# A change to a kernel

A Trainium2 kernel in Tile. Each change is traced through the code before it is run; then its result is given, and at the end why.

## The inputs

From the reference program:

~~~python
D_MODEL = 1024
BATCH = 1
SEQ = 256
DEPTH = 1
DEC_BATCH = 1
DEC_SEQ = 2048
PAST_LEN = 512
GRID_W = 64
N_HEADS = 4
HEAD_DIM = 64
V_DIM = 2 * HEAD_DIM
ATTN_WIDTH = N_HEADS * V_DIM
QK_WIDTH = N_HEADS * 2 * HEAD_DIM
N_FOUR_GROUPS = 4
FOUR_GROUP = 128
FOUR_WIDTH = N_FOUR_GROUPS * FOUR_GROUP
PROJ_WIDTH = 2 * QK_WIDTH + ATTN_WIDTH + FOUR_WIDTH
MIX_WIDTH = ATTN_WIDTH + FOUR_WIDTH
D_FF = 4 * D_MODEL
ROPE_BASE = 10000.0
ROPE_AXIS_DIM = HEAD_DIM // 2
Q_BLOCK = 128
EPS = 1e-6
kernel_name = "hybrid_diffattn_fnet_prefix_dit_step"
_drawn_inputs = setup_inputs
def setup_inputs(seed: int = 0) -> dict:
    key = jax.random.key(seed)
    ks = jax.random.split(key, 24)
    f32 = jnp.float32
    nrm = lambda k, shape, s: (jax.random.normal(k, shape, f32) * s)
    return {
        'x_prompt': nrm(ks[0], (BATCH, SEQ, D_MODEL), 1.0),
        'x_sample': nrm(ks[1], (DEC_BATCH, DEC_SEQ, D_MODEL), 1.0),
        'c': nrm(ks[2], (DEC_BATCH, D_MODEL), 1.0),
        'cache_k': nrm(ks[3], (DEC_BATCH, DEPTH, PAST_LEN, N_HEADS, 2, HEAD_DIM), 1.0),
        'cache_v': nrm(ks[4], (DEC_BATCH, DEPTH, PAST_LEN, N_HEADS, V_DIM), 1.0),
        'c_ctx': nrm(ks[5], (D_MODEL,), 1.0),
        'w_mod': nrm(ks[6], (DEPTH, D_MODEL, 6 * D_MODEL), 0.5 * D_MODEL ** -0.5),
        'b_mod': nrm(ks[7], (DEPTH, 6 * D_MODEL), 0.02),
        'norm1_g': 1.0 + nrm(ks[8], (DEPTH, D_MODEL), 0.02),
        'w_in': nrm(ks[9], (DEPTH, D_MODEL, PROJ_WIDTH), D_MODEL ** -0.5),
        'q_norm_g': 1.0 + nrm(ks[10], (DEPTH, HEAD_DIM), 0.02),
        'k_norm_g': 1.0 + nrm(ks[11], (DEPTH, HEAD_DIM), 0.02),
        'lambda_q1': nrm(ks[12], (DEPTH, HEAD_DIM), 0.1),
        'lambda_k1': nrm(ks[13], (DEPTH, HEAD_DIM), 0.1),
        'lambda_q2': nrm(ks[14], (DEPTH, HEAD_DIM), 0.1),
        'lambda_k2': nrm(ks[15], (DEPTH, HEAD_DIM), 0.1),
        'subln_g': 1.0 + nrm(ks[16], (DEPTH, V_DIM), 0.02),
        'w_four': nrm(ks[17], (DEPTH, N_FOUR_GROUPS, FOUR_GROUP, FOUR_GROUP), FOUR_GROUP ** -0.5),
        'w_out': nrm(ks[18], (DEPTH, MIX_WIDTH, D_MODEL), MIX_WIDTH ** -0.5),
        'norm2_g': 1.0 + nrm(ks[19], (DEPTH, D_MODEL), 0.02),
        'w1': nrm(ks[20], (DEPTH, D_MODEL, D_FF), D_MODEL ** -0.5),
        'w2': nrm(ks[21], (DEPTH, D_FF, D_MODEL), D_FF ** -0.5),
    }
def setup_inputs(seed=0):
    import zlib
    import numpy as np
    out = dict(_drawn_inputs(seed))
    spreads = {}
    factors = {'cache_k': 4.783,
     'cache_v': 4.024,
     'norm1_g': 3.117,
     'q_norm_g': 8.0,
     'k_norm_g': 2.759,
     'lambda_q1': 8.0,
     'lambda_k1': 3.667,
     'lambda_q2': 64.0,
     'lambda_k2': 8.0,
     'subln_g': 23.943,
     'norm2_g': 6.17}
    for name, (base, spread) in spreads.items():
        noise = np.random.default_rng([zlib.crc32(name.encode()), seed]).standard_normal(out[name].shape)
        drawn = base * np.exp(spread * noise) if base else spread * noise
        out[name] = __import__('jax').numpy.asarray(drawn.astype(out[name].dtype))
    for name, factor in factors.items():
        out[name] = (out[name] * factor).astype(out[name].dtype)
    return out
~~~

## The kernel

This version passes the check below. Parts that the changes do not touch are left out, as marked.

~~~python
import functools
import math
from contextlib import ExitStack
import numpy as np
import concourse.bass as bass
import concourse.tile as tile
from concourse import mybir
from concourse.masks import make_identity
F32 = mybir.dt.float32
F32R = mybir.dt.float32r
AF = mybir.ActivationFunctionType
ALU = mybir.AluOpType
# ... lines 13 to 15 left out
P = 128
D = 1024
KD = D // P
NP = 256
NS = 2048
NT = NP + NS
PAST = 512
H = 4
# ... lines 24 to 27 left out
TSTEP, AVS = 5.2, 6
FULL = (4, 14)
PSCALE = 512 / math.sqrt(256 * 128)
def f32(ap):
    return ap.bitcast(F32)
def body(tc, a, out):
    nc = tc.nc
    ctx = ExitStack()
    with ctx:
        const = ctx.enter_context(tc.tile_pool(name="const", bufs=1))
        dram = ctx.enter_context(tc.tile_pool(name="dram", bufs=1, space=DRAM))
        def cst(name, shape, dt=F32):
            return const.tile(shape, dt, tag=name, name=name)
        def scratch(name, shape):
            return dram.tile(shape, F32, tag=name, name=name)
        fp, fs = scratch("fp", [NP, 512]), scratch("fs", [NS // 2, 512])
        fsum, fdif, frev = (scratch(x, [NS // 2, 512]) for x in ("fsum", "fdif", "frev"))
        vs = scratch("vs", [NS, 512])
        NK = (PAST + NS, NP)
# ... lines 47 to 53 stand in the diff
        gates = [scratch(f"gate{n}", [2, D]) for n in range(2)]
        hop = [[scratch(f"hd{p}_{b}", [P, 4, 384]) for b in range(3)] for p in range(8)]
        tsum = [scratch(f"tsum{k}", [P, 3, 512]) for k in range(16)]
        sop = [[scratch(f"sd{p}_{b}", [P, 16, 384]) for b in range(3)] for p in range(8)]
        ident = cst("ident", [P, P])
        make_identity(nc, ident)
        mhalf = cst("mhalf", [P, 16])
        nc.vector.memset(mhalf, -0.5)
        ones = cst("ones", [P, 1])
        nc.vector.memset(ones, 1.0)
        modc = cst("modc", [P, 48, 2])
        scale1 = cst("scale1", [P, KD, 2])
        scale2 = cst("scale2", [P, KD, 2])
        cols = cst("cols", [P, P])
# ... lines 68 to 74 left out
        def mm3(ps, lh, ll, rh, rl, first, last):
            nc.tensor.matmul(ps, lh, rh, start=first, stop=False)
            nc.tensor.matmul(ps, lh, rl, start=False, stop=False)
            nc.tensor.matmul(ps, ll, rh, start=False, stop=last)
# ... lines 79 to 88 left out
        def setup_cond(pool, pps, rows):
            e = pool.tile([16, P], F32, tag="t2", name="e", bufs=6)
            nc.scalar.activation(e, rows[0:16, :], AF.Exp, scale=-1.0)
# ... lines 92 to 95 left out
            nc.tensor.transpose(pr, rows, ident)
            nc.vector.tensor_copy(cols, pr)
            nc.vector.tensor_scalar_mul(cols[:, 96:97], cols[:, 96:97], 1.0 - LAM_INIT)
        GN = []
        def load_gains(pool):
            shift(pool, 64, "p")
            GN.extend(pool.tile([P, P], F32, tag=f"{x}g", name=f"{x}g", bufs=1) for x in "qk")
            qg, kg = GN
            for t, n in ((qg, "q_norm_g"), (kg, "k_norm_g")):
                nc.gpsimd.dma_start(t[:, 0:64], a[n].partition_broadcast(P).rearrange("p o d -> p (o d)"))
            lq = pool.tile([P, 512], F32, tag="ff", name="lq", bufs=4)[:, 0:256].rearrange("p (n d) -> p n d", d=64)
            for i, n in enumerate(("lambda_q1", "lambda_q2", "lambda_k1", "lambda_k2")):
                nc.gpsimd.dma_start(lq[:, i, :], a[n].partition_broadcast(P).rearrange("p o d -> p (o d)"))
# ... lines 109 to 128 left out
        def mod_bias(gi, pm):
            b = cols[:, 32 + gi * 4:32 + gi * 4 + 4].unsqueeze(2).to_broadcast([P, 4, 2])
            nc.vector.tensor_add(modc[:, gi * 4:gi * 4 + 4, :], pm, b)
        def mod_group(t2, pps, gi, w):
            pr = pps.tile([P, 512], F32, tag="pg", name=f"pr{gi}")
            for k in range(KD):
                nc.tensor.matmul(pr[0:2, :], cols[:, k:k + 9:8], w[k // 2][:, k % 2, :], start=(k == 0), stop=(k == KD - 1))
            r = t2(f"mr{gi}")
            nc.scalar.copy(r[0:2, :], pr[0:2, :])
            pm = pps.tile([P, 4, 2], F32, tag="pm", name=f"pm{gi}")
            for j in range(4):
                nc.tensor.transpose(pm[:, j, :], r[0:2, j * P:(j + 1) * P], ident[0:2, 0:2])
            mod_bias(gi, pm)
        def mod_group_v(t2, sums, gi, w):
            for s in range(2):
                acc = t2(f"macc{gi}_{s}")
                for k in range(KD):
                    wk, sc = w[k // 2][:, k % 2, :], cols[:, 8 * s + k:8 * s + k + 1]
                    if k == 0:
                        nc.vector.tensor_scalar_mul(acc, wk, sc)
                    else:
                        nc.vector.scalar_tensor_tensor(acc, wk, sc, acc, op0=ALU.mult, op1=ALU.add)
                nc.vector.tensor_reduce(sums[:, gi % 4, s, :], acc.rearrange("p (c i) -> p c i", i=32), axis=AX.X, op=ALU.add,
                                        apply_transpose=True)
        FIN = {}
        def quads(t2, nm):
            z = t2(nm)[:, 0:224]
            nc.gpsimd.memset(z, 0.0)
            nc.gpsimd.tensor_add(z[:, 96:128], ident[:, 0:32], ident[:, 32:64])
            for q in (2, 3):
                nc.gpsimd.tensor_add(z[:, 96:128], z[:, 96:128], ident[:, 32 * q:32 * q + 32])
            return z
        def mod_sums(t2, pps, sums, gi):
            z = quads(t2, f"quad{gi}")
            FIN[gi] = pm = pps.tile([P, 4, 2, 4], F32, tag="pm", name=f"pm{gi}")
            for q in range(4):
                nc.tensor.matmul(pm, z[:, 96 - 32 * q:224 - 32 * q], sums[:, :, :, q::4], start=(q == 0), stop=(q == 3))
        def mod_finish(gi):
            nc.vector.tensor_add(modc[:, gi * 4:gi * 4 + 16, :].rearrange("p (g j) s -> p g j s", j=4),
                                 FIN.pop(gi).rearrange("p g s j -> p g j s"),
                                 cols[:, 32 + gi * 4:48 + gi * 4].rearrange("p (g j) -> p g j", j=4).unsqueeze(3).to_broadcast([P, 4, 4, 2]))
        def gate_store(t2, pps, n):
            c0 = (16, 40)[n]
            pr = pps.tile([P, 512], F32, tag="pg", name=f"pgate{n}")
            gr = t2(f"gr{n}")
            nc.tensor.transpose(pr[0:16, 0:P], modc[:, c0:c0 + 8, :].rearrange("p k s -> p (k s)"), ident)
            nc.scalar.copy(gr[0:16, 0:P], pr[0:16, 0:P])
            for s in range(2):
                nc.scalar.dma_start(gates[n][s].rearrange("(k p) -> k p", p=P), gr[s:16:2, 0:P])
        def gate_load(dst, n, s):
            nc.sync.dma_start(dst, gates[n][s:s + 1, :].partition_broadcast(P).rearrange("p o d -> p (o d)"))
        def mk_scale(dst, c0, gcol):
            nc.vector.tensor_scalar_add(dst, modc[:, c0:c0 + KD, :], 1.0)
            nc.vector.tensor_mul(dst, dst, cols[:, gcol:gcol + KD].unsqueeze(2).to_broadcast([P, KD, 2]))
        NRS = []
        def norm_sq(pool, xt, nm):
            junk = pool.tile([P, D], mybir.dt.bfloat16, tag="nsq", name=f"nsq{nm}", bufs=1)
            ss = pool.tile([P, 1], F32, tag="nss", name=f"nss{nm}")
            nc.scalar.activation(junk, xt, AF.Square, accum_out=ss)
            nc.vector.tensor_scalar(ss, ss, 1.0 / D, EPS, op0=ALU.mult, op1=ALU.add)
            rs = pool.tile([P, 1], F32, tag="nrs", name=f"nrs{nm}")
            pow_mhalf(rs, ss, 1)
            NRS.append(rs)
        def norm_scale(xt, dst=None):
            nc.vector.tensor_scalar_mul(xt if dst is None else dst, xt, NRS.pop())
        def norm(pool, xt, nm, dst=None):
            norm_sq(pool, xt, nm)
            norm_scale(xt, dst)
        def mod_T(pool, pps, xn, scale, shift0, s, nm, bufs=1):
            hT = pool.tile([P, KD, P], F32, tag="hT", name=f"hT{nm}", bufs=bufs)
            for b in range(2):
                pt = pps.tile([P, 4, P], F32, tag="pt", name=f"pt{nm}_{b}")
                for j in range(4):
                    k = b * 4 + j
                    nc.tensor.transpose(pt[:, j, :], xn[:, k * P:(k + 1) * P], ident)
                for j in range(4):
                    k = b * 4 + j
                    nc.scalar.activation(hT[:, k, :], pt[:, j, :], AF.Identity,
                                         bias=modc[:, shift0 + k, s:s + 1], scale=scale[:, k, s:s + 1])
            return hT
        right = ExitStack()
        with ExitStack() as c1:
            p1 = c1.enter_context(tc.tile_pool(name="p1", bufs=2))
            wp = c1.enter_context(tc.tile_pool(name="p1w", bufs=1))
            pp = c1.enter_context(tc.tile_pool(name="p1p", bufs=2, space=PSUM))
            pps = c1.enter_context(tc.tile_pool(name="p0p", bufs=1, space=PSUM))
            N1 = NT // P
# ... lines 216 to 218 left out
            def t2r(nm):
                return po.tile([P, 512], F32R, tag="t2r", name=nm, bufs=6)
            X, HH, PJ, RS, QK = {}, {}, {}, {}, {}
            def load(i):
                X[i] = p1.tile([P, D], F32, tag="x", name=f"x{i}")
# ... lines 224 to 233 left out
            def proj(i, g):
                ps = pp.tile([P, 512], F32, tag="pj", name=f"pj{i}_{g}", bufs=4)
                hh, hl = HH[i]
                for k in range(KD):
                    mm3(ps, hh[:, k, :], hl[:, k, :], wh[g][k], wl[g][k], k == 0, k == KD - 1)
                PJ[i, g] = ps
            def squares(i, m):
                if m == 0:
                    RS[i] = (p1.tile([P, 16], F32, tag="qss", name=f"qss{i}"), p1.tile([P, 16], F32, tag="qrs", name=f"qrs{i}"))
                ss, rs = RS[i]
                sq = t2(f"sq{i}_{m}")
                nc.scalar.activation(sq, PJ[i, m], AF.Square)
                nc.vector.tensor_reduce(ss[:, m * 8:m * 8 + 8], sq.rearrange("p (g d) -> p g d", d=64), axis=AX.X, op=ALU.add)
                c = slice(m * 8, m * 8 + 8)
                nc.vector.tensor_scalar(ss[:, c], ss[:, c], 1.0 / 64, EPS, op0=ALU.mult, op1=ALU.add)
                nc.gpsimd.tensor_tensor(rs[:, c], ss[:, c], mhalf[:, c], op=ALU.pow)
# ... lines 250 to 293 left out
            def head_T(src, nm):
                pt = pp.tile([P, 4, P], F32, tag="pt", name=f"pt{nm}")
# ... lines 296 to 383 left out
            with tc.manual_schedule():
                with tc.tile_pool(name="p0r", bufs=3) as rows, tc.tile_pool(name="p0m", bufs=KD - 3, side="right") as more:
                    rw = load_cond(p1)
                    wm = []
                    for k in range(KD):
                        wm.append((rows if k < 3 else more).tile([P, 2048], F32, tag="row", name=f"wm{k}"))
# ... lines 390 to 395 left out
                    pt0 = [pp.tile([P, 4, P], F32, tag="pt", name=f"pta0_{b}") for b in range(2)]
# ... lines 397 to 415 left out
                W = {(g, x): [(wp if g == 2 else wr).tile([P, 512], F32R, tag=f"w{x}{g}_{k}", name=f"w{x}{g}_{k}") for k in range(KD)]
                     for g in (1, 0, 3, 2) for x in "hl"}
                wh, wl = ([W[g, x] for g in range(4)] for x in "hl")
                with tc.tile_pool(name="p0h", bufs=6, reuse_waits="tile") as halves:
                    wraw = []
                    def w_half(n):
                        k, h = divmod(n, 2)
                        wraw.append(halves.tile([P, 1024], F32, tag="half", name=f"win{k}_{h}"))
# ... lines 424 to 436 left out
                    pm = pps.tile([P, 10, 2], F32, tag="pg", name="pm10")
                    pq = pps.tile([P, 2, 6], F32, tag="pm", name="pm6")
# ... lines 439 to 496 left out
                            pt1[b] = pp.tile([P, 4, P], F32, tag="pt", name=f"pta1_{b}")
# ... lines 498 to 501 left out
                po = c1.enter_context(tc.tile_pool(name="p1o", bufs=2, reuse_waits="tile"))
# ... lines 503 to 550 left out
            V = nc.vector
# ... lines 552 to 633 left out
        with ExitStack() as c2:
# ... lines 635 to 638 left out
            pp = c2.enter_context(tc.tile_pool(name="f_p", bufs=2, space=PSUM, reuse_waits="tile"))
            ys = [yp.tile([P, NS], F32, tag=f"ys{g}", name=f"ys{g}") for g in range(4)]
            cw = []
            def yT(dst, g, A, B, w, mirror_dst, parity=False):
# ... lines 643 to 653 left out
                def go():
# ... lines 655 to 660 left out
                    V = nc.gpsimd if g == 3 else nc.vector
# ... lines 662 to 723 left out
            REV = {}
            def reverse(n, t):
                d, T = DD[n], n // P // 2
# ... lines 727 to 730 left out
            def even_odd(n, t):
                if (n, t) not in REV:
                    reverse(n, t)
                d, T, ps = DD[n], n // P // 2, REV.pop((n, t))
# ... lines 735 to 762 left out
            with tc.manual_schedule():
# ... lines 764 to 779 left out
                def group_parts(h):
                    r = fw.tile([P, 2, 2, P], F32, tag=f"cw{h}", name=f"cw{h}")
                    nc.scalar.copy(r, pws[h].rearrange("p (g t c) -> p g t c", g=2, t=2))
                    cw.extend(r[:, j] for j in range(2))
                A = [None] * 4
# ... lines 785 to 798 left out
                for g in range(4):
# ... lines 800 to 802 left out
                    B = evac(pa, 1, 512, f"o{g}_1")
# ... lines 804 to 812 left out
                for n, (ea, ma, eb, mb), w, p in (
# ... lines 814 to 817 left out
                    for g in range(4):
                        if n in "pl":
                            nA, nB = (ab_half(g, q, (PR, S3)[n == "l"], MT[m][0], n) for q, m in enumerate((ma, mb)))
# ... lines 821 to 835 left out
        WOUT, LASTO, MIX0 = [], [], []
        c3o = ExitStack()
        with ExitStack() as c3_:
            aks = [kv_even.enter_context(tc.tile_pool(name="a_ke", bufs=1, side="right", reuse_waits="tile")),
                   c3_.enter_context(tc.tile_pool(name="a_ko", bufs=1, side="right", reuse_waits="tile"))]
            at = c3_.enter_context(tc.tile_pool(name="a_t", bufs=2, reuse_waits="tile"))
# ... lines 842 to 845 left out
            pS = c3_.enter_context(tc.tile_pool(name="a_ps", bufs=5, space=PSUM, reuse_waits="tile"))
            PCUT = 1024
            @functools.cache
            def PRO():
                return pPO.tile([P, 512], F32, tag="po", name="po")
            class Head:
                def __init__(self, s, h):
# ... lines 853 to 856 left out
                    self.tok0 = (NP, 0)[s] // P
                    self.hc = slice(h * P, h * P + P)
                def load_k(self):
                    ak = self.ak = kp if self.s else aks[self.h % 2]
                    self.KS = []
                    for m in range(2):
                        t = ak.tile([P, self.nk], F32R, tag=f"KS{m}_{self.s}", name=f"KS{m}{self.nm}")
                        nc.sync.dma_start(f32(t), kd[self.s][self.h, m])
                        self.KS.append(t)
                def load_v(self):
                    s, h, ak = self.s, self.h, self.ak
                    self.V = ak.tile([P, self.nkt, 2, P], F32R, tag=f"V_{s}", name=f"V{self.nm}")
                    nc.sync.dma_start(f32(self.V), vd[s][h])
                    self.vf = {}
                    if not s:
                        for kb in FULL:
                            t = ak.tile([P, 2, P], F32, tag=f"vf{kb}", name=f"vf{kb}{self.nm}")
                            r = (kb - 4) * P
                            nc.sync.dma_start(t, vs[r:r + 2 * P, self.hc].rearrange("(t p) e -> p t e", p=P))
# ... lines 876 to 878 left out
            class Group:
                def __init__(self, hd, g):
                    self.hd, self.g, self.nm = hd, g, f"{hd.nm}_{g}"
                    self.S, self.mx, self.sm, self.p0, self.p1, self.tot = {}, {}, {}, {}, {}, {}
                    self.pt, self.A = {}, {}
                    self.po, self.half = None, []
                    self.nmul = 0
                    self.edge = 20 * g - 1 if hd.h == hd.s == 0 and g < 2 else None
                    self.last = hd.h == H - 1 and g == NS // 256 - 1
                    self.drain = hd.h == H - 1 and g == NS // 256 - 2
                def qload(self):
                    self.Q = at.tile([P, 2, 2, 256], F32R, tag="Q", name=f"Q{self.nm}", bufs=3)
                    nc.sync.dma_start(f32(self.Q), qd[self.hd.s][self.hd.h, self.g])
                    if self.nm == "s0_0":
                        shift(at, 128, "a")
                    self.op = aks[0] if self.last else at
                    self.s0e = self.op.tile([P, 2], F32, tag="s0e", name=f"s0e{self.nm}", bufs=1 if self.last else 6)
                def bank(self, nm, tag):
                    if self.edge is not None:
                        self.edge += 1
                        n = self.edge % (7 if self.last or self.drain else 8)
                        if n == 7:
                            return PRO()
                        tag = "pt" if n > 4 else "S"
                    if self.g == 1 and self.edge == 32:
                        self.edge = None
                    return (pS if tag == "S" else pT).tile([P, 512], F32, tag=tag, name=nm)
                def fill(self, j, m, b):
# ... lines 907 to 911 left out
                    w = min(512, self.hd.nk - b * 512)
                    S = self.bank(f"S{self.nm}_{j}_{m}_{b}", "S")
                    for x in range(2):
                        nc.tensor.matmul(S[:, :w], self.Q[:, x, m, j * P:j * P + P], self.hd.KS[m][:, b * 512:b * 512 + w],
# ... lines 916 to 919 left out
                def comb(self, j, m):
                    nc.vector.tensor_reduce(self.mx[j][:, m, 6:7], self.mx[j][:, m, 0:self.hd.nbk], axis=AX.X, op=ALU.max, negate=True)
                def exp(self, j, m, b):
                    nk, nm = self.hd.nk, f"{self.nm}_{j}"
# ... lines 924 to 930 left out
                    else:
                        x = int(c0 >= PCUT)
                        if (j, x) not in self.p1:
                            self.p1[j, x] = at.tile([P, min(nk, (PCUT, 2560 - PCUT)[x])], F32, tag=f"P1{x}_{self.hd.s}", name=f"P1{nm}_{x}")
                        dst = self.p1[j, x][:, c0 - x * PCUT:c0 - x * PCUT + w]
                    nc.scalar.activation(dst, S, AF.Exp, bias=self.mx[j][:, m, 6:7], accum_out=self.sm[j][:, m, b:b + 1])
                def combine(self, j):
                    nk, tot = self.hd.nk, self.tot[j]
                    nc.vector.tensor_reduce(tot[:, 0:2], self.sm[j][:, :, 0:self.hd.nbk], axis=AX.X, op=ALU.add)
                    nc.vector.reciprocal(tot[:, 2:3], tot[:, 1:2])
                    nc.gpsimd.tensor_scalar(tot[:, 3:4], tot[:, 0:1], tot[:, 2:3], nlam, op0=ALU.mult, op1=ALU.mult)
                    nc.gpsimd.tensor_scalar(self.s0e[:, j:j + 1], tot[:, 0:1], tot[:, 0:1], EPS, op0=ALU.mult, op1=ALU.mult)
                    for x in range(2):
                        lo, hi = (512 if j and self.last else 0, PCUT)[x], min(nk, (PCUT, 2560)[x])
# ... lines 945 to 948 left out
                        nc.gpsimd.tensor_scalar(p, p, tot[:, 3:4], 0.0, op0=ALU.mult, op1=ALU.add)
                        nc.gpsimd.tensor_add(d, d, p)
                def combine_v(self, j):
                    d = self.p0[j][:, 0:512]
                    nc.vector.scalar_tensor_tensor(d, self.p1[j, 0][:, 0:512], self.tot[j][:, 3:4], d, op0=ALU.mult, op1=ALU.add)
                def tr(self, kb):
                    if not kb:
                        self.edge = -1 if self.last else None
                    if self.drain and kb == 10:
                        self.edge = -1
                    pt = self.bank(f"pt{self.nm}_{kb}", "pt")
                    for t in range(2):
                        for j in range(2):
                            c = (t * 2 + j) * P
                            nc.tensor.transpose(pt[:, c:c + P], self.p0[j][:, (kb + t) * P:(kb + t + 1) * P], ident)
                    self.pt[kb] = pt
                def ah(self, kb):
                    full = kb in self.hd.vf
                    t = at.tile([P, 512], F32 if full else F32R, tag="af" if full else "ah", name=f"ah{self.nm}_{kb}", bufs=2 if full else 4)
                    (nc.vector.tensor_copy if self.drain and kb == FULL[0] else nc.scalar.copy)(t, self.pt[kb])
                    self.A[kb] = [t]
                def al(self, kb):
                    t = at.tile([P, 512], F32R, tag="al", name=f"al{self.nm}_{kb}", bufs=4)
                    nc.vector.tensor_sub(t, self.pt[kb], f32(self.A[kb][0]))
                    self.A[kb].append(t)
                def mul(self, kb):
                    if self.po is None:
                        self.po = PRO()
                    A = self.A.pop(kb)
                    for t in range(2):
                        c = slice(t * 256, t * 256 + 256)
                        first = self.nmul == 0
                        self.nmul += 1
                        last = self.nmul == self.hd.nkt
                        if len(A) == 1:
                            x = P if kb in self.half and not t else 0
                            nc.tensor.matmul(self.po[:, x:256], self.hd.vf[kb][:, t, :], A[0][:, t * 256 + x:t * 256 + 256], start=first, stop=last)
                        else:
                            mm3(self.po[:, 0:256], self.hd.V[:, kb + t, 0, :], self.hd.V[:, kb + t, 1, :], A[0][:, c], A[1][:, c], first, last)
                def mul_part(self, kb):
                    self.half.append(kb)
                    nc.tensor.matmul(self.po[:, 0:P], self.hd.vf[kb][:, 0, :], self.A[kb][0][:, 0:P], start=False, stop=False)
# ... lines 991 to 1015 stand in the diff
                    self.tl = [at.tile([P, 10], F32, tag="tlp", name=f"tl{self.nm}_{j}") for j in range(2)]
                def scores(self, j, m):
                    for x in range(2):
                        nc.tensor.matmul(PRO()[:, 256:512], self.Q[:, x, m, j * P:j * P + P], self.hd.KS[m],
                                         start=False, stop=(x == 1), skip_group_check=True)
                def rowmax(self, j, m):
                    nc.vector.tensor_reduce(self.tl[j][:, m:m + 1], PRO()[:, 256:512], axis=AX.X, op=ALU.max, negate=True)
                def exp(self, j, m):
                    d = at.tile([P, 256], F32, tag=f"P{m}_1", name=f"P{m}{self.nm}_{j}", bufs=2 - m)
                    (self.p1 if m else self.p0)[j] = d
                    nc.scalar.activation(d, PRO()[:, 256:512], AF.Exp, bias=self.tl[j][:, m:m + 1], accum_out=self.tl[j][:, 2 + m:3 + m])
                def combine(self, j):
                    t, p = self.tl[j], self.p1[j]
                    nc.vector.reciprocal(t[:, 4:5], t[:, 3:4])
                    nc.gpsimd.tensor_scalar(t[:, 5:6], t[:, 2:3], t[:, 4:5], nlam, op0=ALU.mult, op1=ALU.mult)
                    nc.gpsimd.tensor_scalar(self.s0e[:, j:j + 1], t[:, 2:3], t[:, 2:3], EPS, op0=ALU.mult, op1=ALU.mult)
                    nc.gpsimd.tensor_scalar(p, p, t[:, 5:6], 0.0, op0=ALU.mult, op1=ALU.add)
                    nc.gpsimd.tensor_add(self.p0[j], self.p0[j], p)
                def ah(self):
                    t = at.tile([P, 512], F32R, tag="ahp", name=f"ah{self.nm}", bufs=1)
                    nc.scalar.copy(t, self.pt[0])
                    self.A[0] = [t]
                def al(self):
# ... lines 1039 to 1055 stand in the diff
            T = TSTEP
            u = T / 5.0
            def load_wout():
                ak = aks[0]
                wv = a["w_out"][0].rearrange("(k p) n -> p k n", p=P)
                ts = [ak.tile([P, NK[0]], F32R, tag=f"KS{m}_0", name=f"wout{m}") for m in range(2)]
                ts.append(ak.tile([P, NK[0] // P, 2, P], F32R, tag="V_0", name="wout2").rearrange("p t x e -> p (t x e)"))
                for n, k in ((0, 0), (0, 1), (1, 2), (1, 3), (2, 4), (2, 5), (2, 6), (2, 7)):
# ... lines 1064 to 1079 stand in the diff
                add(base - 18 * T + 0.7 if h else -3.04 * T, hd.load_k)
                add(base - 14 * T + 0.7 if h else 0.9 * T, hd.load_v)
                add(base + 2 * T + 0.7, hp.load_k)
                add(base + 2 * T + 0.71, hp.load_v)
                gp = Prompt(hp, 0)
                G = [base + (AVS + 4 * g) * T for g in range(8)]
                add(G[1] - 3 * T, gp.qload)
                for j in range(2):
                    for m in range(2):
# ... lines 1089 to 1097 stand in the diff
                    for st in range(4):
                        j, m = divmod(st, 2)
                        t0 = base + st * T
                        for b in range(hd.nbk):
                            add(t0 - T + (0.76 + 0.66 * b) * u, gr.fill, j, m, b)
                            add(t0 - T + (1.26 + 0.66 * b) * u, gr.rowmax, j, m, b)
                            add(t0 + 0.66 * b * u, gr.exp, j, m, b)
                        add(t0 - 0.45 * u, gr.comb, j, m)
                        if m:
                            add(t0 + (4.5 if gr.last and j else 5.9) * u, gr.combine, j)
                            if gr.last and j:
                                add(t0 + T + 5.3 * u, gr.combine_v, j)
                    kbs = list(range(0, hd.nkt, 2))
                    for q in range(4):
                        w = base + (AVS + q) * T
                        if q % 2 == 0:
                            order = [kbs.pop(0) for _ in range(2)]
                            tr_t, ah_t, al_t = [0.7, 2.2], [3.3, 3.8], [4.6, 5.2]
                        else:
                            order = [kbs.pop(0) for _ in range(3)]
                            tr_t, ah_t, al_t = [0.7, 2.2, 3.86], [3.3, 3.8, 4.4], [None, 4.6, 5.2]
                        for n, kb in enumerate(order):
                            add(w + tr_t[n] * u, gr.tr, kb)
                            add(w + (2.0 if gr.drain and kb == FULL[0] else ah_t[n]) * u, gr.ah, kb)
                            if al_t[n]:
                                add(w + al_t[n] * u, gr.al, kb)
                            add(w + T + (3.9 + 0.01 * n) * u, gr.mul, kb)
# ... lines 1125 to 1140 stand in the diff
        ORDER = (1, 6, 2, 7, 5, 4, 3)
        NF = DFF // P // 2
        w1s = a["w1"][0].rearrange("(k p) f -> p k f", p=P)
        RAW, HR = {}, {}
        def bf(q):
            b, f = divmod(q, NF)
            return b, (NF - 1 - f if b % 2 else f)
        def raw(nm, src):
            t = ms1.tile([P, 512], F32, tag="raw", name=nm, bufs=8)
            nc.sync.dma_start(t.rearrange("p (k f) -> p k f", f=src.shape[-1]) if len(src.shape) == 3 else t, src)
            return t
        def w_load(q):
            RAW[q] = {}
# ... lines 1154 to 1168 left out
        def op(nm, shared=True):
# ... lines 1170 to 1172 left out
        def t_load(n):
            p, k = PO[n // 16], n % 16
            TR[n] = []
            for rc in {1: (11,), 2: (21,), 3: (22,), 5: (0,), 7: (1,), 6: (2,), 4: (2, 21)}[p]:
                r, c = divmod(rc, 10)
                src = w2s[:, r - 1, k, (c - 1) * 512:c * 512] if r else tsum[k][:, c]
                TR[n].append(raw(f"b{rc}_{n}", src))
        def t_prep(n):
# ... lines 1181 to 1183 left out
            hi, lo = op(f"T{n}", n % (16 + AHEAD) < OPB)
            nc.scalar.copy(hi, src)
# ... lines 1186 to 1191 left out
        def s_prep(m):
# ... lines 1193 to 1195 left out
            nc.scalar.copy(hi, src)
# ... lines 1197 to 1204 left out
        ITEMS.append((NQ - 1, 3))
# ... lines 1206 to 1209 left out
        def w_cast(n):
            if n < len(ITEMS):
                q, p = wset(ITEMS[n][0]), ITEMS[n][1]
                if (q, p) not in WO5:
                    WO5[q, p] = op(f"W{q}_{p}")
                    nc.scalar.copy(WO5[q, p][0], RAW[q][LEFT[p]])
                    LO.append((q, p))
# ... lines 1217 to 1221 left out
        def h_halves(b, p, x):
            HR[b, p] = []
            for n in range(2):
                t = ms2s.tile([P, 2, 384], F32R, tag=f"s{x}", name=f"hs{b}_{p}_{n}", bufs=2)
                nc.sync.dma_start(f32(t), hop[p][b][:, 2 * n:2 * n + 2, :])
                HR[b, p].append((slice(2 * n, 2 * n + 2), f32(t)))
# ... lines 1228 to 1230 left out
        def h_parts(b, p):
# ... lines 1232 to 1238 left out
            src = src if isinstance(src, list) else [(slice(0, 4), src)]
            def high():
                for c, t in src:
                    nc.scalar.copy(hi[:, c, :], t)
# ... lines 1243 to 1273 left out
        NTH = NT // P // 2
# ... lines 1275 to 1277 left out
        with c3o, ExitStack() as c4, ExitStack() as c4x, ExitStack() as c4w:
            tm = c4.enter_context(tc.tile_pool(name="o_m", bufs=2, reuse_waits="tile"))
            wl1 = c4.enter_context(tc.tile_pool(name="o_wl", bufs=1, reuse_waits="tile"))
            t4 = c4.enter_context(tc.tile_pool(name="o_t", bufs=2, reuse_waits="tile"))
            shift(t4, 128, "o")
            wh1 = c4.enter_context(tc.tile_pool(name="o_wh", bufs=1, reuse_waits="tile"))
            tg = c4.enter_context(tc.tile_pool(name="o_g", bufs=2, reuse_waits="tile"))
            tx = c4x.enter_context(tc.tile_pool(name="o_x", bufs=2, reuse_waits="tile"))
            wp0 = c4w.enter_context(tc.tile_pool(name="o_w0", bufs=1, reuse_waits="tile"))
            pp = c4.enter_context(tc.tile_pool(name="o_p", bufs=2, space=PSUM, reuse_waits="tile"))
            g1 = [tg.tile([P, D], F32, tag=f"g1_{s}", name=f"g1_{s}", bufs=1) for s in range(2)]
            WO = [[[q.tile([P, 512], F32R, tag=f"wo{x}{hf}_{k}", name=f"wo{x}{hf}_{k}") for k in range(KD)] for x, q in zip("hl", qs)]
                  for hf, qs in ((0, (wp0, wp0)), (1, (wh1, wl1)))]
            M, XT, XN, HT, PS = {}, {}, {}, {}, {}
            def w_split(hf, k0=0, k1=KD):
# ... lines 1293 to 1300 stand in the diff
                    XT[i] = [f32(ms2s.tile([P, 2, 384], F32R, tag="sh", name=f"xo{i}_{hf}", bufs=2)).rearrange("p a b -> p (a b)")[:, 0:512]
                             for hf in range(2)]
                    for hf in range(2):
                        nc.sync.dma_start(XT[i][hf], src[:, hf * 512:hf * 512 + 512])
                else:
# ... lines 1306 to 1325 stand in the diff
                nc.vector.tensor_sub(ml, mT, f32(mh))
                M[i] = [[t[:, k, :] for k in range(KD)] for t in (mh, ml)]
            def x_half(i, hf):
                return XT[i][hf] if i == LAST else XT[i][:, hf * 512:hf * 512 + 512]
            def out_mm(i, hf, k0=0, k1=KD):
                mh, ml = M[i]
                if not k0:
                    PS[i, hf] = pp.tile([P, 512], F32, tag="po", name=f"po4_{i}_{hf}", bufs=3)
                po = PS[i, hf]
                wh, wl = WO[hf]
                for k in range(k0, k1):
                    mm3(po, mh[k], ml[k], wh[k], wl[k], k == 0, k == KD - 1)
            def out_post(i, hf):
                s = 1 if i < 2 else 0
# ... lines 1340 to 1348 left out
            def x_norm(i):
                XN[i] = tg.tile([P, D], F32, tag="xn", name=f"xn{i}")
                norm(t4, XT[i], f"b{i}", XN[i])
            def finish(i):
# ... lines 1353 to 1355 left out
                b, c = t // 3, slice(t % 3 * P, t % 3 * P + P)
# ... lines 1357 to 1363 left out
                T = [t4.tile([P, 4, P], F32, tag="ht", name=f"ht{n}_{t}", bufs=6) for n in range(4)]
                nc.gpsimd.tensor_sub(T[0], b12, b11)
                nc.gpsimd.tensor_sub(T[1], b22, T[0])
                nc.gpsimd.tensor_sub(T[2], b22, b12)
                nc.gpsimd.tensor_sub(T[3], T[1], b21)
                for p, src in ((1, b11), (6, T[1]), (2, b21), (7, T[2]), (5, T[0]), (4, T[3]), (3, b22)):
                    nc.sync.dma_start(hop[p][b][:, :, c], src)
            with tc.manual_schedule():
                N4 = len(seq)
                s0, s1, s2 = seq[:3]
                mix_load(s1)
                x_load(s0)
# ... lines 1376 to 1379 left out
                mix(s0)
                w_split(1, 1, 4)
                out_mm(s0, 1, 0, 2)
                for fn in LASTO[:2]:
                    fn()
                w_split(1, 4)
                out_mm(s0, 1, 2, 4)
                for fn in LASTO[2:]:
                    fn()
                mix(s1)
                out_mm(s0, 1, 4)
# ... lines 1391 to 1397 left out
                out_post(s0, 1)
                out_mm(s0, 0)
                out_post(s1, 1)
                mix(s2)
                out_post(s0, 0)
                x_store(s0)
                x_norm(s0)
# ... lines 1405 to 1410 left out
                finish(s0)
                for n, i in enumerate(seq[2:], 2):
# ... lines 1413 to 1444 left out
        with c5r, ExitStack() as c5:
            hp.update((p, c5.enter_context(tc.tile_pool(name=f"m_h{p}", bufs=1, reuse_waits="tile"))) for p in (3, 4, 5, 7, 2))
            shift(hp[3], 64, "h")
            t5 = c5.enter_context(tc.tile_pool(name="m_t", bufs=2, reuse_waits="tile"))
            pp = c5.enter_context(tc.tile_pool(name="m_p", bufs=2, space=PSUM, reuse_waits="tile"))
            PSB, U, G = {}, {}, {}
# ... lines 1451 to 1458 left out
            def ts_load(k):
                TS[k] = ms1.tile([P, 4, 384], F32, tag="hr", name=f"ts{k}", bufs=3).rearrange("p a b -> p (a b)").rearrange("p (n c) -> p n c", n=3)
# ... lines 1461 to 1467 left out
            def mms(q, p):
                b = q // NF
                bank = {1: "A", 2: "A", 6: "B", 7: "B", 5: "C", 3: "C", 4: "D"}[p]
                first = p in (1, 6, 5, 4)
                if first:
                    PSB[q, bank] = pp.tile([P, 384], F32, tag=f"p{bank}", name=f"p{bank}{q}")
                ps = PSB[q, bank]
                (wh, wl), (hh, hl) = WO5[wset(q), p], HO[b, p]
                for k in range(4):
                    c = slice(k * P, k * P + P)
                    nc.tensor.matmul(ps, wh[:, c], hh[:, k, :], start=first and k == 0, stop=False, skip_group_check=True)
                    nc.tensor.matmul(ps, wh[:, c], hl[:, k, :], start=False, stop=False, skip_group_check=True)
                    nc.tensor.matmul(ps, wl[:, c], hh[:, k, :], start=False, stop=k == 3, skip_group_check=True)
                return ps
            SQ = []
            def squares():
                for q, nm, z in SQ:
                    g = t5.tile([P, 384], F32, tag=f"g{nm}", name=f"g{nm}_{q}")
                    nc.scalar.activation(g, z, AF.Relu)
                    nc.scalar.activation(g, g, AF.Square)
                    G[q, nm] = g
                SQ.clear()
            def post(q, p, ps):
# ... lines 1491 to 1493 left out
                if p == 1:
                    nc.scalar.copy(new("s"), ps)
                elif p == 6:
                    nc.vector.tensor_add(new("2"), ps, U[q, "s"])
                elif p == 2:
                    SQ.append((q, "11", ps))
                elif p == 7:
                    nc.vector.tensor_add(new("3"), ps, U[q, "s"])
                else:
# ... lines 1503 to 1507 left out
                    SQ.append((q, {5: "22", 4: "21", 3: "12"}[p], z))
            def g_add(q, n):
                g11, g12, g21, g22 = (G[q, x] for x in ("11", "12", "21", "22"))
# ... lines 1511 to 1513 left out
                elif n == 1:
                    nc.gpsimd.tensor_sub(t, G[q, 0], g11)
                elif n == 2:
                    nc.gpsimd.tensor_sub(t, g11, g12)
                else:
                    nc.gpsimd.tensor_sub(t, g21, G[q, 1])
                G[q, n] = t
            def g_stores(q, n):
                b, fp = bf(q)
                for p, x in (((1, "11"), (4, "22"), (2, "21")) if n == 0 else ((5, 0), (6, 1), (7, 2), (3, 3))):
                    nc.sync.dma_start(sop[p][b][:, fp, :], G[q, x])
            FIN = {}
            def flat(nm):
                return ms1.tile([P, 4, 384], F32, tag="hr", name=nm, bufs=3).rearrange("p a b -> p (a b)")
            def fin_norm():
                rs = fss[:, 3:4]
                xn = FIN["x"] = flat("xnf")
                for hf in range(2):
                    nc.scalar.activation(xn[:, hf * 512:hf * 512 + 512], XT[LAST][hf], AF.Square, accum_out=fss[:, hf:hf + 1])
# ... lines 1533 to 1538 left out
            def fin_T(n):
# ... lines 1540 to 1542 left out
                bank, k0, k1 = (("C", 0, 3), ("D", 3, 6), ("D", 6, 8))[n]
                pt = pp.tile([P, 384], F32, tag=f"p{bank}", name=f"ptf{n}")
# ... lines 1545 to 1554 left out
            def fin_sums(n):
                b11, b21, b12, b22 = FIN["a"][:, 0], FIN["a"][:, 1], FIN["h"][:, 0:4, :], FIN["h"][:, 4:8, :]
                if n == 0:
                    T = FIN["T"] = flat("tf").rearrange("p (n k t) -> p n k t", n=3, t=P)
                    nc.vector.tensor_sub(T[:, 0], b12, b11)
                    nc.vector.tensor_sub(T[:, 1], b22, T[:, 0])
                else:
                    T = FIN["T"]
# ... lines 1563 to 1568 left out
            FINISH = {10: (fin_norm, ()), 12: (fin_scale, ()), 13: (fin_T, (0,)), 14: (fin_T, (1,)), 15: (fin_T, (2,)),
# ... lines 1570 to 1572 left out
            with tc.manual_schedule():
                for n, (q, p) in enumerate(ITEMS):
                    b, last = q // NF, q % NF == NF - 1 and q // NF < 2
# ... lines 1576 to 1596 left out
                    fn, args = FINISH.get(n, (None, ()))
# ... lines 1598 to 1660 left out
        with ExitStack() as c6:
            wk = own["wk"] = c6.enter_context(tc.tile_pool(name="y_w", bufs=2, reuse_waits="tile"))
            t6 = own["t6"] = c6.enter_context(tc.tile_pool(name="y_t", bufs=2, reuse_waits="tile"))
            pp = c6.enter_context(tc.tile_pool(name="y_p", bufs=2, space=PSUM, reuse_waits="tile"))
# ... lines 1665 to 1763 left out
    return dict(att=att, four=four, xnew=xnew)
# ... lines 1765 to 1815 left out
~~~

## The check

Each version is built for the chip and then run in the instruction-level simulator with its race detector on. The run must end, and the outputs must be finite and agree with the reference within bounds. A version can fail by a data race, a semaphore race, a deadlock, NaN or inf, wrong values, a read of memory that it has not written, or a refusal by the build. The simulator fills memory that was never written with NaN and refuses most reads of bytes that still belong to an earlier tile. Tile gives a tile its slot at its first write; tiles of one tag take their slots in the order in which the code first writes them, while other ready work may be reordered; a deadlock over slots is found when the kernel is built. The race detector takes semaphore waits and drains, with what follows from them, as order. Queue order serves between TensorE's matmuls and transposes, except in the row-tile case below; on another engine it does not order a compute instruction's write after an earlier compute instruction's read, whatever the distance. It also counts as data races, when nothing orders them, two engines on one PSUM bank and 32-partition quadrant, reads included; two matmuls from different row tiles of one tiling mode into one bank and quadrant; and two Pool instructions in which different Q7 cores both read or both write the same 16 partitions, the cores being counted from each operand's start partition. A wait on an engine's compute instruction covers its earlier compute instructions. Most reads of SBUF or PSUM bytes last written under another tensor's name are refused, padding included.

## Change 1, to the kernel above

~~~diff
--- before.py
+++ after.py
@@ -47,7 +47,8 @@
         kd = [scratch(f"kd{s}", [H, 2, P, NK[s]]) for s in range(2)]
         vd = [scratch(f"vd{s}", [H, P, NK[s] // P, 2, P]) for s in range(2)]
         qd = [scratch(f"qd{s}", [H, (NS, NP)[s] // 256, P, 2, 2, 256]) for s in range(2)]
-        att = [scratch(f"att{i}", [P, 512]) for i in range(NT // P)]
+        att = [scratch(f"att{i}", [512, 2 * P]) for i in range(NT // 256)]
+        rsd = [scratch(f"rs{h}", [NT // 256, 256]) for h in range(H)]
         four = scratch("four", [512, NT])
         xnew = [scratch(f"xnew{i}", [P, D]) for i in range(NT // P)]
         HB = NT // 2
@@ -991,25 +992,29 @@
                 def o1(self):
                     self.oT = self.op.tile([P, 256], F32, tag="oT", name=f"oT{self.nm}", bufs=1 if self.last else 2)
                     nc.scalar.copy(self.oT, self.po[:, 0:256])
+                def oq(self):
+                    self.osq = self.op.tile([P, 256], F32, tag="rb", name=f"osq{self.nm}", bufs=2)
+                    nc.scalar.activation(self.osq, self.oT, AF.Square)
                 def o2(self):
                     for j in range(2):
-                        nc.tensor.transpose(self.po[:, 256 + j * P:256 + j * P + P], self.oT[:, j * P:j * P + P], ident)
-                def o3(self):
-                    self.o = self.op.tile([P, 256], F32, tag="o", name=f"o{self.nm}")
-                    nc.vector.tensor_copy(self.o, self.po[:, 256:512])
-                def o4(self):
-                    osq = self.op.tile([P, P], F32, tag="osq", name=f"osq{self.nm}", bufs=1)
+                        nc.tensor.matmul(PRO()[:, 256 + 2 * self.hd.s + j:257 + 2 * self.hd.s + j], self.osq[:, j * P:j * P + P], ones, start=True, stop=True)
+                def o5(self):
                     self.oss = self.op.tile([P, 4], F32, tag="oss", name=f"oss{self.nm}")
-                    for j in range(2):
-                        nc.scalar.activation(osq, self.o[:, j * P:j * P + P], AF.Square, accum_out=self.oss[:, j:j + 1])
-                def o5(self):
-                    nc.vector.scalar_tensor_tensor(self.oss[:, 0:2], self.oss[:, 0:2], 1.0 / P, self.s0e, op0=ALU.mult, op1=ALU.add)
+                    nc.vector.scalar_tensor_tensor(self.oss[:, 0:2], PRO()[:, 256 + 2 * self.hd.s:258 + 2 * self.hd.s], 1.0 / P, self.s0e, op0=ALU.mult, op1=ALU.add)
                     pow_mhalf(self.oss[:, 2:4], self.oss[:, 0:2], 2)
+                def place(self):
+                    return nc.gpsimd if self.last else nc.sync, self.hd.tok0 // 2 + self.g
                 def o6(self):
-                    for j in range(2):
-                        c = slice(j * P, j * P + P)
-                        nc.gpsimd.tensor_scalar(self.o[:, c], self.o[:, c], self.oss[:, 2 + j:3 + j], 0.0, op0=ALU.mult, op1=ALU.add)
-                        (nc.gpsimd if self.last else nc.sync).dma_start(att[self.hd.tok0 + self.g * 2 + j][:, self.hd.hc], self.o[:, c])
+                    q, n = self.place()
+                    q.dma_start(rsd[self.hd.h][n].rearrange("(j p) -> p j", p=P), self.oss[:, 2:4])
+                def o7(self):
+                    q, n = self.place()
+                    self.rb = self.op.tile([P, 256], F32, tag="rb", name=f"rb{self.nm}", bufs=2)
+                    q.dma_start(self.rb, rsd[self.hd.h][n:n + 1].partition_broadcast(P).rearrange("p o d -> p (o d)"))
+                def o8(self):
+                    q, n = self.place()
+                    nc.gpsimd.tensor_mul(self.oT, self.oT, self.rb)
+                    q.dma_start(att[n][self.hd.hc], self.oT)
             class Prompt(Group):
                 def qload(self):
                     super().qload()
@@ -1039,17 +1044,15 @@
                     t = at.tile([P, 512], F32R, tag="alp", name=f"al{self.nm}", bufs=1)
                     nc.vector.tensor_sub(t, self.pt[0], f32(self.A[0][0]))
                     self.A[0].append(t)
-                def mul(self, j):
+                def mul(self):
                     (ah, al), V = self.A[0], self.hd.V
-                    n = 0
                     for t in range(2):
-                        c = slice((t * 2 + j) * P, (t * 2 + j) * P + P)
-                        for l, r in ((ah[:, c], V[:, t, 0, :]), (ah[:, c], V[:, t, 1, :]), (al[:, c], V[:, t, 0, :])):
-                            n += 1
-                            nc.tensor.matmul(PRO()[:, 256 + j * P:256 + j * P + P], l, r, start=False, stop=(n == 6), skip_group_check=True)
-                def o3(self):
-                    self.o = self.op.tile([P, 256], F32, tag="o", name=f"o{self.nm}")
-                    nc.vector.tensor_copy(self.o, PRO()[:, 256:512])
+                        c = slice(t * 256, t * 256 + 256)
+                        for n, (l, r) in enumerate(((0, ah), (1, ah), (0, al))):
+                            nc.tensor.matmul(PRO()[:, 256:512], V[:, t, l, :], r[:, c], start=False, stop=(t == 1 and n == 2), skip_group_check=True)
+                def o1(self):
+                    self.oT = self.op.tile([P, 256], F32, tag="oT", name=f"oT{self.nm}", bufs=2)
+                    nc.scalar.copy(self.oT, PRO()[:, 256:512])
             ev = []
             def add(t, fn, *args):
                 ev.append((t, len(ev), fn, args))
@@ -1064,16 +1067,10 @@
                     w = f32(ts[n])[:, k % 2 * D:k % 2 * D + D] if n < 2 else f32(ts[n])[:, (k - 4) * D:(k - 3) * D]
                     nc.sync.dma_start(w, wv[:, k, :])
                     WOUT.append(w)
-                MIX0.extend((f32(ts[0])[:, 2 * D:2 * D + 512], f32(ts[2])[:, 4 * D:5 * D].rearrange("p (k t) -> p k t", t=P)))
-                nc.sync.dma_start(MIX0[1][:, 4:8, :], four[:, 0:P].rearrange("(k p) t -> p k t", p=P))
+                MIX0.append(f32(ts[2])[:, 4 * D:5 * D].rearrange("p (k t) -> p k t", t=P))
+                nc.sync.dma_start(MIX0[0][:, 4:8, :], four[:, 0:P].rearrange("(k p) t -> p k t", p=P))
             def mix0_load():
-                nc.sync.dma_start(MIX0[0], att[0])
-            def mix0_tr(gr):
-                MIX0.append(gr.bank("pmx0", "pt"))
-                for k in range(4):
-                    nc.tensor.transpose(MIX0[2][:, k * P:k * P + P], MIX0[0][:, k * P:k * P + P], ident)
-            def mix0_copy():
-                nc.scalar.activation(MIX0[1][:, 0:4, :].rearrange("p k t -> p (k t)"), MIX0[2], AF.Copy, scale=cols[:, 96:97])
+                nc.sync.dma_start(MIX0[0][:, 0:4, :], att[0][:, 0:P].rearrange("(k p) t -> p k t", p=P))
             for h in range(H):
                 hd, hp = Head(0, h), Head(1, h)
                 base = h * 32 * T
@@ -1089,9 +1086,9 @@
                         for t, fn in ((0.4, gp.scores), (0.85, gp.rowmax), (2.7, gp.exp)):
                             add(G[1 + 2 * j + m] + t * u, fn, j, m)
                     add(G[2 + 2 * j] + 8 * u, gp.combine, j)
-                for t, fn, *args in ((0.25, gp.tr, 0), (0.9, gp.ah), (1.4, gp.al), (15.4, gp.mul, 0), (17.0, gp.mul, 1),
-                                     (20.85, gp.o3), (39.5, gp.o4), (40.2, gp.o5), (40.6, gp.o6)):
-                    add(G[5] + (t - 5 if h == H - 1 and t > 30 else t) * u, fn, *args)
+                for t, fn, *args in ((0.25, gp.tr, 0), (0.9, gp.ah), (1.4, gp.al), (17.0, gp.mul), (20.85, gp.o1), (21.3, gp.oq),
+                                     (28.6, gp.o2), (29.9, gp.o5), (33.0, gp.o6), (44.0, gp.o7), (49.0, gp.o8)):
+                    add(G[5] + t * u, fn, *args)
                 for g in range(hd.ng):
                     gr = Group(hd, g)
                     add(base - (4 if h or g > 1 else 3) * T + 0.6 * u if base else -3.03 * T, gr.qload)
@@ -1125,16 +1122,14 @@
                             if q == 3 and not n:
                                 add(w + 3.95 * u, gr.mul_part, kb)
                     w = base + (AVS + 5) * T + 1.0 * u
-                    for t, fn in ((0, gr.o1), (0.4, gr.o2), (0.75 if gr.last else 4.25, gr.o3), (8.5, gr.o4), (9.2, gr.o5), (9.6, gr.o6)):
+                    for t, fn in ((0, gr.o1), (0.4, gr.oq), (2.3, gr.o2), (3.3, gr.o5), (6.0, gr.o6), (9.0, gr.o7), (13.6, gr.o8)):
                         if gr.last and t:
                             LASTO.append(fn)
                         else:
                             add(w + t * u, fn)
                     base += 4 * T
             add(base - 16 * T, load_wout)
-            add(base + T + 0.7 * u, mix0_load)
-            add(base + (AVS - 1) * T + 2.5 * u, mix0_tr, gr)
-            add(base + (AVS - 1) * T + 4.45 * u, mix0_copy)
+            add(base + (AVS - 2) * T + 0.7 * u, mix0_load)
             with tc.manual_schedule():
                 for _, _, fn, args in sorted(ev, key=lambda e: (e[0], e[1])):
                     fn(*args)
@@ -1293,8 +1288,12 @@
                 c = slice(hf * 512, hf * 512 + 512)
                 wh, wl = WO[hf]
                 for k in range(k0, k1):
-                    nc.scalar.copy(wh[k], WOUT[k][:, c])
-                    nc.vector.tensor_sub(wl[k], WOUT[k][:, c], f32(wh[k]))
+                    if k < H:
+                        nc.scalar.activation(wh[k], WOUT[k][:, c], AF.Copy, scale=cols[:, 96:97])
+                        nc.vector.scalar_tensor_tensor(wl[k], WOUT[k][:, c], cols[:, 96:97], f32(wh[k]), op0=ALU.mult, op1=ALU.subtract)
+                    else:
+                        nc.scalar.copy(wh[k], WOUT[k][:, c])
+                        nc.vector.tensor_sub(wl[k], WOUT[k][:, c], f32(wh[k]))
             def x_load(i):
                 src = a["x_prompt"][0][i * P:i * P + P] if i < 2 else a["x_sample"][0][i * P - NP:i * P - NP + P]
                 if i == LAST:
@@ -1306,20 +1305,12 @@
                     XT[i] = tx.tile([P, D], F32, tag="x", name=f"xo{i}", bufs=3)
                     nc.sync.dma_start(XT[i], src)
             def mix_load(i):
-                am = tx.tile([P, 512], F32, tag="am", name=f"am{i}")
-                nc.sync.dma_start(am, att[i])
-                mT = tx.tile([P, 8, P], F32, tag="mT", name=f"mT{i}")
+                M[i] = mT = tx.tile([P, 8, P], F32, tag="mT", name=f"mT{i}")
+                c = i % 2 * P
+                nc.sync.dma_start(mT[:, 0:4, :], att[i // 2][:, c:c + P].rearrange("(k p) t -> p k t", p=P))
                 nc.sync.dma_start(mT[:, 4:8, :], four[:, i * P:i * P + P].rearrange("(k p) t -> p k t", p=P))
-                M[i] = am, mT
             def mix(i):
-                if i == s0:
-                    mT = MIX0[1]
-                else:
-                    am, mT = M[i]
-                    pm = PRO().rearrange("p (k t) -> p k t", t=P)
-                    for k in range(4):
-                        nc.tensor.transpose(pm[:, k, :], am[:, k * P:k * P + P], ident)
-                    nc.scalar.activation(mT[:, 0:4, :], pm, AF.Copy, scale=cols[:, 96:97])
+                mT = MIX0[0] if i == s0 else M[i]
                 mh = tm.tile([P, KD, P], F32R, tag="mh", name=f"mh{i}")
                 ml = tm.tile([P, KD, P], F32R, tag="ml", name=f"ml{i}")
                 nc.vector.tensor_copy(mh, mT)
~~~

### Trace

**Step 1. Hunks in order.**
- Scratch: `att` becomes 9 DRAM tiles `[512, 256]`; new `rsd[h]`, `[9, 256]`.
- Group tail: `oq` squares `oT` into tag `rb`; `o2` makes two N=1 matmuls into the `PRO()` bank, columns 256 + 2s + j; `o5` reads them; `o6`/`o7` pass the reciprocal roots through `rsd`; `o8` multiplies and stores. Tags `o` and `osq` go.
- Prompt: `mul` writes the transposed product into columns 256:512; `o1` replaces `o3`.
- `load_wout`/`MIX0`: one view left; `mix0_tr`, `mix0_copy` and their PSUM bank go.
- Event times of prompt, group and `mix0_load` change.
- `w_split`: rows k < 4 are scaled by `cols[:, 96:97]`.
- `mix_load`/`mix`: read transposed `att`; tag `am` goes.

**Step 2. Sizes and indices.** `place()` gives `tok0 // 2 + g`. For s=0, `tok0` is 2, so n runs 1..8; for s=1 n is 0. Nine `att` tiles and nine `rsd` rows match. The write `att[n][self.hd.hc]` covers rows h·128..h·128+127 and 256 columns, the shape of `oT`. The read `att[i // 2][:, c:c + P]` with `(k p) t -> p k t` gives `[128, 4, 128]`, k the head. Tile i=2 reads `att[1]` columns 0:128 (g=0, j=0); i=17 reads `att[8]` columns 128:256 (g=7, j=1). These agree.

**Step 3. Arithmetic of the norm.** `osq` is `[e, 256]`. With `osq[:, j*P:j*P+P]` stationary and `ones` `[128,1]` moving, the output is `[query, 1]`, the sum over e. `o5` adds 1/P of it to `s0e`, as before, with one PSUM tensor input and one SBUF input, which VectorE allows. The row is stored at `j*128 + p`, read back broadcast over partitions, and multiplies `oT[e, q]` by column q. The values match the old per-partition scale.

**Step 4. Does `start=True` in `o2` destroy an open accumulation?** T = 5u. With G[k] as the code's time, group k-1 has its last `mul` at G[k]+3.9u (to 3.92u), `o1` at +6.0u, `oq` at +6.4u, `o2` at +8.3u and `o5` at +9.3u. Group k's first `mul`, itself `start=True`, comes at G[k]+8.9u. So `o2` lies after the old group's stop and before the new group's start. The second N=1 matmul clears bits of the first, yet only bits are cleared and the data remain. The same holds for `o5` reading after 8.9u: that matmul writes columns 0:256 only.

**Step 5. Prompt in the same bank.** `gp.mul` at G[5]+17u uses `start=False`. Are bits of 256:512 clear? Group 4's `o2` set two columns at G[5]+8.3u, and group 5's first matmul cleared the whole bank at +8.9u. Nothing else writes there before 17u, while group 4's `o5` reads at 9.3u, earlier. The first of six matmuls overwrites, five add. `o1` reads at G[6]+0.85u, before group 5's `o2` at G[6]+8.3u. Prompt `o2` at G[5]+28.6u is G[6]+8.6u, between group 5's `o2` and group 6's first matmul at 8.9u. Its columns 258:260 differ from 256:258. `scores` for k=1..4 at G[k]+0.4u find bits cleared at G[k]-11.1u, after the `o2` at G[k]-11.7u. All closed by those times.

**Step 6. Prompt product.** `tr` lays blocks at `(t*2+j)*P`; `slice(t*256, t*256+256)` takes both j for key tile t. `V[:, t, l, :]` stationary gives `[e, 256]`. Terms hi·hi, lo·hi, hi·lo all appear, as in `mm3`.

**Step 7. Slots in the total order.** Tag `oT`, two slots: the prompt holds one from G[6]+0.85u to G[7]+9u. Group 5 holds the other from G[6]+6u to +19.6u; group 6 asks at G[7]+6u, after that release. Tag `rb`, two slots: prompt `osq` G[6]+1.3u to 8.6u, group 5 `osq` 6.4u to 8.3u, group 5 `rb` 15u to 19.6u, prompt `rb` G[7]+4u to 9u, group 6 `osq` G[7]+6.4u to 8.3u. Never more than two are live. Tag `oss`: prompt 9.9u to 13u with group 5 at 9.3u to 12u, two slots. No allocation needs a later release.

**Step 8. Last group.** `LASTO` is now `oq, o2, o5, o6, o7, o8`. `LASTO[:2]` runs `oq, o2`; the rest follows before `mix(s1)`. `PRO()` was already used there, and `mix` no longer touches it. In `aks[0]`, `o`+`osq` (1536 bytes) become `rb` (2048), growth 512; `at` goes from 2560 to 2048, so attention is unchanged, and later `am` frees 4096. `mix_load(s1)` precedes `o8` in code; the token-to-group mapping is unchanged, and the old stores stood after that read too. The definition of `seq` is left out.

**Step 9. `mix0_load`.** Final base is 128T, so G[7] of h=3 is 130T. Prompt `o8` is at 130T+9u; `mix0_load` at 132T+0.7u = 130T+10.7u. All four head rows of `att[0]` were stored earlier in code, so Tile puts the wait on the DRAM tile. `MIX0[0]` is elements 4096:5120 of the 5120-element `V_0` tile; `k` 4:8 are loaded in `load_wout`, 0:4 here. `mix(s0)` then reads fully written bytes under the same tile.

**Step 10. Removed bank call.** `mix0_tr` advanced `edge` between the ninth and tenth `tr`. Now `tr(18)` has edge 9, 9 % 7 = 2, tag `S`, the eighth such bank of this run, reusing kb 4's slot, whose `ah` is long issued.

**Step 11. DMA ordering and weights.** `o6` to `o7` is a DRAM write then read; the same queue gives no order, but `rsd` is a Tile-tracked tile, so a completion wait stands between. The `(j p) -> p j` store is 256 short runs, on `nc.sync` far under 65,535 per engine. The broadcast source is legal. In `w_split`, partition p is feature p of head k, the same index the old scale used; `wh` rounds W·g and `wl` is W·g − wh. Both VectorE tensor inputs start at partition 0. Whether left-out lines use the old `att` shape cannot be seen.

**Step 12. Weighing.** No fault was found. The riskiest access is `o2`'s `start=True` in the shared bank, closed by its times, 8.3u and 8.6u, against the stop at 3.92u and the next `start` at 8.9u. The forecast is a pass, with some doubt over unseen lines.

Verdict before the run: it passes the check (chance of passing: 86 in 100).

### Result

The version passed the check. It also gave the right result on a Trainium2 chip.

## Why change 1 passed

A near version deadlocked:

~~~text
DeadlockException: Deadlock detected!
Tile osqs0_5_7345 (needed by I-7346, InstActivation from kernel.py::997) is waiting for a slot of tag 'osq' of pool 'a_t' (bufs=1); all of that tag's slots are held by osqp0_0_7277.
Tile Ss1_0_0_0_3_7362 (needed by I-7363, InstMatmult from kernel.py::916) is waiting for a slot of tag 'S' of pool 'a_ps' (bufs=5); all of that tag's slots are held by Ss0_7_1_1_3_7295, Ss0_7_1_1_4_7301, Ss1_0_0_0_0_7337, Ss1_0_0_0_1_7347, Ss1_0_0_0_2_7352.
If the tiles on a line above must be live at the same time, raise bufs= for their tag or give some of them another tag.
  line 1802, in kernel: with tile.TileContext(nc, schedule_with_timeline_sim=True) as tc:
~~~

From that version to this one:

~~~diff
--- before.py
+++ after.py
@@ -994,12 +994,12 @@
                     nc.scalar.copy(self.oT, self.po[:, 0:256])
                 def oq(self):
-                    self.osq = self.op.tile([P, 256], F32, tag="osq", name=f"osq{self.nm}", bufs=1)
+                    self.osq = self.op.tile([P, 256], F32, tag="rb", name=f"osq{self.nm}", bufs=2)
                     nc.scalar.activation(self.osq, self.oT, AF.Square)
                 def o2(self):
                     for j in range(2):
-                        nc.tensor.matmul(PRO()[:, 256 + j:257 + j], self.osq[:, j * P:j * P + P], ones, start=True, stop=True)
+                        nc.tensor.matmul(PRO()[:, 256 + 2 * self.hd.s + j:257 + 2 * self.hd.s + j], self.osq[:, j * P:j * P + P], ones, start=True, stop=True)
                 def o5(self):
                     self.oss = self.op.tile([P, 4], F32, tag="oss", name=f"oss{self.nm}")
-                    nc.vector.scalar_tensor_tensor(self.oss[:, 0:2], PRO()[:, 256:258], 1.0 / P, self.s0e, op0=ALU.mult, op1=ALU.add)
+                    nc.vector.scalar_tensor_tensor(self.oss[:, 0:2], PRO()[:, 256 + 2 * self.hd.s:258 + 2 * self.hd.s], 1.0 / P, self.s0e, op0=ALU.mult, op1=ALU.add)
                     pow_mhalf(self.oss[:, 2:4], self.oss[:, 0:2], 2)
                 def place(self):
@@ -1010,5 +1010,5 @@
                 def o7(self):
                     q, n = self.place()
-                    self.rb = self.op.tile([P, 256], F32, tag="rb", name=f"rb{self.nm}", bufs=1)
+                    self.rb = self.op.tile([P, 256], F32, tag="rb", name=f"rb{self.nm}", bufs=2)
                     q.dma_start(self.rb, rsd[self.hd.h][n:n + 1].partition_broadcast(P).rearrange("p o d -> p (o d)"))
                 def o8(self):
@@ -1088,5 +1088,5 @@
                     add(G[2 + 2 * j] + 8 * u, gp.combine, j)
                 for t, fn, *args in ((0.25, gp.tr, 0), (0.9, gp.ah), (1.4, gp.al), (17.0, gp.mul), (20.85, gp.o1), (21.3, gp.oq),
-                                     (29.55, gp.o2), (30.6, gp.o5), (33.0, gp.o6), (36.0, gp.o7), (41.0, gp.o8)):
+                                     (28.6, gp.o2), (29.9, gp.o5), (33.0, gp.o6), (44.0, gp.o7), (49.0, gp.o8)):
                     add(G[5] + t * u, fn, *args)
                 for g in range(hd.ng):
~~~

The riskiest place is the tail where the prompt and group 5 overlap. With T = 5u, prompt `oq` is at G[6]+1.3u and group 5's at G[6]+6.4u. Prompt `o2`, which frees the prompt's square, comes only at G[6]+8.6u. The `osq` line with `tag="rb"` and `bufs=2` gives both squares a slot. Later `rb` uses never exceed two either.

The near version had `tag="osq"`, `bufs=1`, with prompt `o2` at G[6]+9.55u. For head 0, in code order: `osqs0_5` at 31T+1.4u waits for `osqp0_0`. The exp of `Ss0_7_1_1_3`, at 31T+1.98u, is behind it on ScalarE. The fill of `Ss1_0_0_0_3`, at 31T+2.74u, needs an S slot. Prompt `o2`, at 31T+4.55u, is behind that fill on TensorE. That is the printed cycle. Moving `o2` to 31T+3.6u alone would likely not break it (not run).

The same edit closes a further hazard. At 9.55u the `start=True` would have cleared group 6's bits, set by its first matmul at 8.9u (not run). At 8.6u it precedes that matmul. It now also precedes group 5's `o5` at 9.3u, so the columns had to be separated by `2 * self.hd.s`. The slot rule comes from the code and message, the bit clearing from the Trainium skill's PSUM page.

The trace in hindsight. The forecast was right. Step 7 decided it: it listed the `rb` holders (prompt square 1.3u to 8.6u, group 5's 6.4u to 8.3u, then the two broadcasts) and found at most two live; recounted, these hold. Steps 4 and 5 close the bank hazard with 8.3u, 8.6u and 8.9u, also confirmed. Step 12 ranked that bank above the slots, though the near run broke on a slot. Steps 8 and 11 left the definition of `seq` and other uses of `att` to unseen lines; the passing run and the right result on the chip settle both doubts.

To carry over. When a second stream's tail is interleaved into an in-order schedule, list first write and last read of each shared tag against `bufs`, and check every `start=True` in a shared PSUM bank against the open accumulation's first and last matmul.
